# A change to a kernel

A Trainium2 kernel in raw Bass. Each change is traced through the code before it is run; then its result is given, and at the end why.

## The inputs

From the reference program:

~~~python
D_MODEL = 1024
BATCH = 1
SEQ = 256
DEPTH = 2
DEC_BATCH = 8
DEC_SEQ = 8
PAST_LEN = 2048
PAGE_SIZE = 128
D_MIX = 2 * D_MODEL
HG_WIDTH = D_MIX // 2
HG_KDIM = 128
HG_HEADS = HG_WIDTH // HG_KDIM
HG_VDIM = HG_WIDTH // HG_HEADS
HG_CHUNK = 32
LB_FLOOR = 1e-30
M_DINNER = D_MIX - HG_WIDTH
M_HEADDIM = 64
M_HEADS = M_DINNER // M_HEADDIM
M_DSTATE = 128
M_GROUPS = 2
CONV_W = 4
CONV_DIM = M_DINNER + 2 * M_GROUPS * M_DSTATE
M_CHUNK = 64
DT_MIN = 0.001
DT_MAX = 0.1
D_FF = 2816
EPS = 1e-6
PROJ_SIZES = (HG_HEADS * HG_KDIM, HG_HEADS * HG_KDIM, HG_HEADS * HG_VDIM, HG_HEADS * HG_VDIM, M_DINNER, CONV_DIM, M_HEADS)
D_PROJ = sum(PROJ_SIZES)
PROJ_SPLITS = tuple(int(s) for s in np.cumsum(PROJ_SIZES)[:-1])
kernel_name = "hymba_hgrn2_mamba2_macaron_step"
_drawn_inputs = setup_inputs
def setup_inputs(seed: int = 0) -> dict:
    key = jax.random.key(seed)
    ks = jax.random.split(key, 24)
    f32 = jnp.float32
    def nrm(k, shape, fan):
        return jax.random.normal(k, shape, f32) * (fan ** -0.5)
    def gauss(k, shape, s=1.0):
        return jax.random.normal(k, shape, f32) * s
    dt = jnp.exp(jax.random.uniform(ks[9], (DEPTH, M_HEADS), f32) * (math.log(DT_MAX) - math.log(DT_MIN)) + math.log(DT_MIN))
    return {
        "x_prompt": gauss(ks[0], (BATCH, SEQ, D_MODEL)),
        "x_sample": gauss(ks[1], (DEC_BATCH, DEC_SEQ, D_MODEL)),
        "state_hgrn": gauss(ks[2], (DEPTH, DEC_BATCH, HG_HEADS, HG_KDIM, HG_VDIM), 0.5),
        "state_ssm": gauss(ks[3], (DEPTH, DEC_BATCH, M_HEADS, M_HEADDIM, M_DSTATE), 0.5),
        "state_conv": gauss(ks[4], (DEPTH, DEC_BATCH, CONV_W - 1, CONV_DIM)),
        "w_in": nrm(ks[5], (DEPTH, D_MODEL, D_PROJ), D_MODEL),
        "hg_lb_logits": gauss(ks[6], (DEPTH, HG_HEADS * HG_KDIM)),
        "conv_w": nrm(ks[7], (DEPTH, CONV_W, CONV_DIM), CONV_W),
        "conv_b": gauss(ks[8], (DEPTH, CONV_DIM), 0.02),
        "dt_bias": dt + jnp.log(-jnp.expm1(-dt)),
        "a_log": jnp.log(jax.random.uniform(ks[10], (DEPTH, M_HEADS), f32, minval=1.0, maxval=16.0)),
        "d_skip": 1.0 + gauss(ks[11], (DEPTH, M_HEADS), 0.1),
        "hg_norm_w": 1.0 + gauss(ks[12], (DEPTH, HG_WIDTH), 0.05),
        "ssm_norm_w": 1.0 + gauss(ks[13], (DEPTH, M_DINNER), 0.05),
        "w_out": nrm(ks[14], (DEPTH, D_MIX, D_MODEL), D_MIX),
        "ffn1_w_gate": nrm(ks[15], (DEPTH, D_MODEL, D_FF), D_MODEL),
        "ffn1_w_up": nrm(ks[16], (DEPTH, D_MODEL, D_FF), D_MODEL),
        "ffn1_w_down": nrm(ks[17], (DEPTH, D_FF, D_MODEL), D_FF),
        "ffn2_w_gate": nrm(ks[18], (DEPTH, D_MODEL, D_FF), D_MODEL),
        "ffn2_w_up": nrm(ks[19], (DEPTH, D_MODEL, D_FF), D_MODEL),
        "ffn2_w_down": nrm(ks[20], (DEPTH, D_FF, D_MODEL), D_FF),
        "norm_gain": 1.0 + gauss(ks[21], (DEPTH, 6, D_MODEL), 0.05),
    }
def setup_inputs(seed=0):
    import zlib
    import numpy as np
    out = dict(_drawn_inputs(seed))
    spreads = {}
    factors = {}
    for name, (base, spread) in spreads.items():
        noise = np.random.default_rng([zlib.crc32(name.encode()), seed]).standard_normal(out[name].shape)
        drawn = base * np.exp(spread * noise) if base else spread * noise
        out[name] = __import__('jax').numpy.asarray(drawn.astype(out[name].dtype))
    for name, factor in factors.items():
        out[name] = (out[name] * factor).astype(out[name].dtype)
    return out
~~~

## The kernel

This version passes the check below. Parts that the changes do not touch are left out, as marked.

~~~python
from contextlib import ExitStack
import concourse.bass as bass
from concourse import mybir
F32 = mybir.dt.float32
F32R = mybir.dt.float32r
I32 = mybir.dt.int32
U8 = mybir.dt.uint8
ACT = mybir.ActivationFunctionType
ALU = mybir.AluOpType
ds = bass.ds
P = 128
LAYERS = 2
D = 1024
DT_ = D // P
SEQ = 256
NB, SL = 8, 8
NS = NB * SL
T = SEQ + NS
FF = 2816
FT = FF // P
KD = 128
HH_ = 8
HG = 4
MH, HD = 16, 64
PAIRS = MH // 2
CT = 12
CW = 4
PADP = CW - 1 + SEQ
PADS = CW - 1 + SL
XBW = PADP + NB * PADS
# ... lines 31 to 36 left out
UNIT = 2048
U_UP1 = 0
U_DOWN1 = U_UP1 + FT
U_IN = U_DOWN1 + FT // 2
U_OUT = U_IN + 26
U_UP2 = U_OUT + 8
U_DOWN2 = U_UP2 + FT
UNITS = U_DOWN2 + FT // 2
LEVELS = (1, 2, 4, 8, 16, 32, 64)
SLOT_HEADS = (2, 1, 1)
# ... lines 47 to 51 left out
TILES = ((0, 128), (128, 128), (256, 64))
TURNS = (0, 2, 1)
SPARE = ((0, 0, 192), (1, 192, 128))
ROWS = ((slice(0, 128), slice(0, 2)), (slice(0, 64), slice(2, 3)))
class Signal:
    def __init__(self, ctx, nc, name, per_layer, before=0):
        self.sem = ctx.enter_context(nc.semaphore(name))
        self.per_layer, self.before = per_layer, before
    def after(self, l, n):
        return l * self.per_layer + (n + self.before)
# ... lines 62 to 64 left out
def build(nc, a, o, ctx):
    base = (nc.sbuf_base + 31) // 32 * 32
    top = nc.sbuf_usable_end
    def place(name, shape, dtype, at):
        size = 4 if dtype in (F32, F32R, I32) else 1
        n = size
        for s in shape[1:]:
            n *= s
        assert at + n <= top, (name, at + n, top)
        return nc.alloc_sbuf_tensor_at(name, shape, dtype, offset=at), (at + n + 31) // 32 * 32
    at = base
    X, at = place("X", [P, DT_, T], F32, at)
    at_xh = at
    XH, at = place("XH", [P, DT_, T], F32R, at)
    at_xl = at
    XL, at = place("XL", [P, DT_, T], F32R, at)
    at_hh = at
    HH, at = place("HH", [P, FT, T], F32R, at)
    at_hl = at
    HL, at = place("HL", [P, FT, T], F32R, at)
    RAW, at = place("RAW", [P, 2, UNIT], F32, at)
    WH, at = place("WH", [P, 2, UNIT], F32R, at)
    WL, at = place("WL", [P, 2, UNIT], F32R, at)
    IDENT, at = place("IDENT", [P, P], F32, at)
    ONES, at = place("ONES", [P, P], F32, at)
    TRI, at = place("TRI", [P, P], F32, at)
    USTR, at = place("USTR", [P, P], F32, at)
    TRI8, at = place("TRI8", [NS, NS], F32, at)
# ... lines 93 to 98 stand in the diff
    EPST, at = place("EPST", [P, 1], F32, at)
    FREE, at = place("FREE", [P, 1], F32, at)
    FREEV, at = place("FREEV", [P, 1], F32, at)
    ROOT, at = place("ROOT", [P, T], F32, at)
    RINV, at = place("RINV", [P, T], F32, at)
    WDT, at = place("WDT", [P, DT_, MH], F32, at)
# ... lines 105 to 111 stand in the diff
    PROWB, e = place("PROWB", [48, LAYERS, P], F32, e)
    IT, e = place("IT", [P, P], I32, e)
# ... lines 114 to 119 left out
    FB, e = place("FB", [NS, 2, NB], F32, e)
# ... lines 121 to 132 left out
    PRE1, _ = place("PRE1", [P, HG, T], F32, at_hh + 8 * T * 4)
    KF1, _ = place("KF1", [P, HG, T], F32, at_hh + 12 * T * 4)
    QF1, _ = place("QF1", [P, HG, T], F32, at_hl + 8 * T * 4)
    VF1, _ = place("VF1", [P, HG, T], F32, at_hl + 12 * T * 4)
    GO1, _ = place("GO1", [P, HG, T], F32, at_hl + 4 * T * 4)
# ... lines 138 to 140 left out
    SQO, _ = place("SQO", [P, HG, T], F32, at_w)
    RTO, _ = place("RTO", [P, T], F32, at_w + HG * T * 4)
    VF0, e = place("VF0", [P, HG, T], F32, e)
    PROJ = ((PRE0, KF0, QF0, VF0, GO0), (PRE1, KF1, QF1, VF1, GO1))
# ... lines 145 to 157 left out
    at_acc = e
    ACC, e = place("ACC", [P, 2, 4, XBW], F32, e)
    XC, e = place("XC", [P, CT, T], F32, e)
    Z, _ = place("Z", [P, PAIRS, T], F32, at_hl + 8 * T * 4)
    at_dtx = e
    DTX, e = place("DTX", [P, 3, MH * HD], F32, e)
    BTOK, e = place("BTOK", [P, 3, 2 * P], F32, e)
    GM, em = place("GM", [P, 3, 2, P], F32, at_hh + tail + NB * KD * 4)
    assert em <= at_hl
# ... lines 167 to 173 stand in the diff
    CO, _ = place("CO", [27, CT * P], F32, at_hh + 8 * T * 4)
# ... lines 175 to 190 stand in the diff
    def gain(i, k):
        return PAR[:, C_GAIN + 8 * i + k:C_GAIN + 8 * i + k + 1]
    def col(c):
        return PAR[:, c:c + 1]
    def sig(name, per_layer=0, before=0):
        return Signal(ctx, nc, name, per_layer, before)
# ... lines 197 to 205 left out
    const_step = sig("const_step")
# ... lines 207 to 209 left out
    unit_done = sig("unit_done", UNITS, 2)
# ... lines 211 to 248 left out
    hs_stored = tuple(sig(f"hs_stored{s}", 2 * 16 * n, 16) for s, n in enumerate(SLOT_HEADS))
# ... lines 250 to 263 left out
    wdt_in = sig("wdt_in", 16)
    dtp_ready = sig("dtp_ready", 1)
# ... lines 266 to 272 stand in the diff
    pads_ready = sig("pads_ready", 3)
    xb_ready = sig("xb_ready", 12)
# ... lines 275 to 279 left out
    csturn_ready = sig("csturn_ready", 1)
    co_ready = sig("co_ready", 1)
    co_stored = sig("co_stored", 32)
    xturn_ready = sig("xturn_ready", 3)
    dtx_ready = sig("dtx_ready", 3)
# ... lines 285 to 297 stand in the diff
    hts_turned = sig("hts_turned", PAIRS)
    hts_ready = sig("hts_ready", PAIRS)
    y_ready = sig("y_ready", PAIRS)
    y2_ready = sig("y2_ready", PAIRS)
# ... lines 302 to 308 stand in the diff
    yz_ready = sig("yz_ready", 2)
    sqs_ready = sig("sqs_ready", 2)
# ... lines 311 to 313 left out
    ysn_ready = sig("ysn_ready", PAIRS)
# ... lines 315 to 320 left out
    def unit(u0, i=None, step=2):
        if i is None:
            return u0 % 2, u0, u0 // 2
        return u0 % 2, i * step + u0, i * (step // 2) + u0 // 2
    @block.sync
    def _(sp):
# ... lines 327 to 346 left out
        def fetch_columns(l, w, u, c0):
            slot, n, _ = u
            sp.wait_ge(lo_ready.sem, lo_ready.after(l, n) + (1 - 2))
            src = w[ds(l, 1), :, ds(c0, 256)].rearrange("o (k p) c -> p (o k) c", p=P)
            sp.dma_start(RAW[:, slot, :].rearrange("p (k c) -> p k c", c=256), src).then_inc(raw_landed[slot].sem, 16)
        def fetch_rows(l, w, u, r0):
            slot, n, _ = u
            sp.wait_ge(lo_ready.sem, lo_ready.after(l, n) + (1 - 2))
            src = w[ds(l, 1), ds(r0, 256), :].rearrange("o (k p) c -> p (o k) c", p=P)
            sp.dma_start(RAW[:, slot, :].rearrange("p (k c) -> p k c", c=D), src).then_inc(raw_landed[slot].sem, 16)
        def ffn(l, up, down, g, u_, d):
            for j in range(FT // 2):
                fetch_columns(l, a[g], unit(up, j), j * 256)
                fetch_columns(l, a[u_], unit(up + 1, j), j * 256)
            for j in range(5):
# ... lines 362 to 367 stand in the diff
                for c, c0 in enumerate((COL_F, COL_Q, COL_V, COL_GO)):
                    for s in range(2):
                        fetch_columns(l, a["w_in"], unit(U_IN + 2 * c + s, g, 8), g * 512 + (c0 + 256 * s))
            for first, n, c0 in ((U_IN + 16, 3, COL_X), (U_IN + 22, 2, COL_Z)):
# ... lines 372 to 380 stand in the diff
            dst = (o["y_prompt"][0][n * P:(n + 1) * P, :] if n < 2 else o["y_sample"].rearrange("b t d -> (b t) d"))
            sp.dma_start(dst, YROW[0:TILES[n][1], n, :]).then_inc(y_stored.sem, 16)
        sp.wait_ge(y_stored.sem, 48)
    @block.gpsimd
    def _(pool):
        nc.gpsimd.iota(IT[:], pattern=[[1, P]], base=0, channel_multiplier=0).then_inc(iota_done.sem, 1)
        nc.gpsimd.iota(IS[:], pattern=[[0, P]], base=0, channel_multiplier=1).then_inc(iota_done.sem, 1)
        nc.gpsimd.iota(IBK[:], pattern=[[-SL, NB]], base=0, channel_multiplier=1).then_inc(iota_done.sem, 1)
        def blocked(src, n):
            return (src.rearrange("p (o v) -> p o v", o=1).broadcast_to([NS, NB, n]),
                    BLK[:].rearrange("p (b o) -> p b o", o=1).broadcast_to([NS, NB, n]))
        def hgrn(l, g):
# ... lines 393 to 401 left out
            for h in range(HG):
# ... lines 403 to 413 left out
                nc.gpsimd.tensor_tensor(
# ... lines 415 to 420 stand in the diff
                                    ONES[:, 0:1].rearrange("p (a b) -> p a b", a=1).broadcast_to([P, CT, 3]),
                                    ALU.mult).then_inc(cs_ready.sem, 1)
# ... lines 423 to 429 stand in the diff
                pool.wait_ge(dtx_ready.sem, dtx_ready.after(l, j + 1))
                nc.gpsimd.tensor_tensor(
                    WX[0:tn, n, :].rearrange("p (h d) -> p h d", d=HD),
# ... lines 433 to 444 stand in the diff
                nc.gpsimd.tensor_tensor(SR[:, par], SG[:, par],
                                        RINV[:].rearrange("p (o t) -> p o t", o=1).broadcast_to([P, 2, T]),
# ... lines 447 to 458 left out
    def _(act):
        def copy(out, in_, scale=1.0):
            return nc.scalar.activation(out, in_, ACT.Copy, scale=scale)
# ... lines 462 to 469 left out
        for n, (t0, tn) in enumerate(TILES):
# ... lines 471 to 587 left out
        def hgrn(l, g):
# ... lines 589 to 633 left out
            if g == 1:
                act.wait_ge(hs_stored[2].sem, hs_stored[2].after(l, 16))
            copy(HH[:, 4 * g:4 * g + 4, :], SQO[:]).then_inc(ohh_ready.sem, 1)
        def softplus(l):
            for f in range(2):
                for r, n in ROWS:
                    if f == 0:
                        act.wait_ge(dt_step.sem, dt_step.after(l, 4))
                        nc.scalar.activation(DTW[r, 2, n], DTW[r, 1, n], ACT.Exp).then_inc(dt_exp.sem, 1)
# ... lines 643 to 658 stand in the diff
            conv_silu(l, 0)
# ... lines 660 to 663 left out
            gate(l, 3)
# ... lines 665 to 677 stand in the diff
                tn = TILES[n][1]
                act.wait_ge(xturn_ready.sem, xturn_ready.after(l, j + 1))
                copy(BTOK[0:tn, n, :], PS[0:tn, 5 if j == 1 else 2, 0:2 * P]).then_inc(btok_ready.sem, 1)
            act.wait_ge(ht1p_ready.sem, ht1p_ready.after(l, 1))
            copy(HT1[:].rearrange("p (g c) -> p g c", g=2), PS[:, 0:2, :]).then_inc(ht1_ready.sem, 1)
            act.wait_ge(csturn_ready.sem, csturn_ready.after(l, 1))
            copy(CO[:].rearrange("p (b c) -> p b c", b=3), PS[0:27, 5:8, :]).then_inc(co_ready.sem, 1)
# ... lines 685 to 710 stand in the diff
            split_hi(l, unit(U_OUT + 2))
            split_hi(l, unit(U_OUT + 3))
# ... lines 713 to 717 left out
            for c in range(4):
                act.wait_ge(ysn_ready.sem, ysn_ready.after(l, 2 * c + 2))
                copy(HH[:, 8 + 2 * c:10 + 2 * c, :], Z[:, 2 * c:2 * c + 2]).then_inc(yh_ready.sem, 1)
            for s in ms_stored + sp_stored:
                act.wait_ge(s.sem, s.after(l, s.per_layer))
# ... lines 723 to 749 left out
        for n, (t0, tn) in enumerate(TILES):
# ... lines 751 to 753 left out
    def _(dve):
        V = nc.vector
        def split_lo(l, u):
            slot, n, _ = u
# ... lines 758 to 778 left out
        dve.wait_ge(const_step.sem, 8)
        V.scalar_tensor_tensor(TRI8[:], FIX[0:NS, 0:NS], 8.0, TRI[0:NS, 0:NS], ALU.is_lt, ALU.mult).then_inc(const_step.sem, 1)
        V.scalar_tensor_tensor(USTR8[:], FIX[0:NS, 0:NS], 8.0, USTR[0:NS, 0:NS], ALU.is_lt, ALU.mult).then_inc(const_step.sem, 1)
        V.tensor_tensor(FIT[:], FIX[:], TRI[:], ALU.mult).then_inc(const_step.sem, 1)
        dve.wait_ge(const_step.sem, 11)
        for i in range(8):
            V.tensor_scalar(FGE[:, i], FIT[:], float(1 << i), None, ALU.is_ge).then_inc(const_step.sem, 1)
        dve.wait_ge(const_step.sem, 19)
        V.tensor_copy(MASK[:, 0], IDENT[:]).then_inc(const_step.sem, 1)
        V.tensor_tensor(MASK[:, 1:8], FGE[:, 0:7], FGE[:, 1:8], ALU.subtract).then_inc(const_step.sem, 1)
        V.tensor_scalar(FB[:, 0], IBK[:], 0.0, None, ALU.is_ge).then_inc(const_step.sem, 1)
        V.tensor_scalar(FB[:, 1], IBK[:], float(SL), None, ALU.is_ge).then_inc(const_step.sem, 1)
# ... lines 791 to 796 stand in the diff
        pa = PS[:, 6, 0:2 * NROW_A].rearrange("p (l c) -> p l c", l=2)
# ... lines 798 to 805 left out
        V.tensor_tensor(LBW[:, 3], LBW[:, 0], LBW[:, 2], ALU.subtract).then_inc(lb_step.sem, 1)
        V.tensor_tensor(LBW[:, 4], LBW[:, 1], LBW[:, 2], ALU.subtract).then_inc(lb_step.sem, 1)
# ... lines 808 to 850 left out
        def post_norm(l, i, last_unit, then=None):
# ... lines 852 to 859 left out
            def add(c):
# ... lines 861 to 912 left out
        def decays(l, g):
            pre, kf = PROJ[g][0:2]
            dve.wait_ge(fsig_ready.sem, fsig_ready.after(l, g * 4 + 4))
            for h in range(HG):
                w = [col(g * 4 + (b + h)) for b in (C_OML, C_LBF)]
                V.tensor_scalar(pre[:, h], pre[:, h], w[0], w[1], ALU.mult, ALU.add).then_inc(fk_ready.sem, 1)
                V.tensor_scalar(kf[:, h], kf[:, h], w[0], None, ALU.mult).then_inc(fk_ready.sem, 1)
# ... lines 920 to 928 left out
        def hgrn(l, g):
            PRE, KF, QF, _, GO = PROJ[g]
# ... lines 931 to 936 left out
            for i, m in enumerate(LEVELS, 1):
                w1, w2 = halves(W[:, i % 2], m)
                k1, _ = halves(KF[:], m)
                _, q2 = halves(QF[:], m)
                s1, _ = halves(SUF[:], m)
# ... lines 942 to 1004 left out
        def dt_rest(l):
            def step(k, f):
                dve.wait_ge(dt_step.sem, dt_step.after(l, 2 * k))
                for r, n in ROWS:
                    f(r, n).then_inc(dt_step.sem, 1)
# ... lines 1010 to 1014 left out
            step(6, lambda r, n: V.scalar_tensor_tensor(DTW[r, 3, n], DTW[r, 1, n], 0.0, DTW[r, 3, n], ALU.is_equal, ALU.add))
            step(7, lambda r, n: V.tensor_tensor(DTW[r, 3, n], DTW[r, 3, n], DTW[r, 2, n], ALU.mult))
            step(8, lambda r, n: V.scalar_tensor_tensor(DTT[r, n], DTW[r, 0, n], 0.0, DTW[r, 3, n], ALU.max, ALU.add))
# ... lines 1018 to 1042 stand in the diff
                b = 3 if j == 1 else 0
                V.tensor_tensor(DTX[0:tn, n, :].rearrange("p (h d) -> p h d", d=HD),
                                PS[0:tn, b:b + 2, :].rearrange("p b (h d) -> p (b h) d", d=HD),
                                DTT[0:tn, n, :].rearrange("p (h o) -> p h o", o=1).broadcast_to([tn, MH, HD]),
                                ALU.mult).then_inc(dtx_ready.sem, 1)
                dve.wait_ge(g_ready.sem, g_ready.after(l, j + 1))
                tri = TRI if n < 2 else TRI8
                V.tensor_tensor(GM[0:tn, n, :, 0:tn], PS[0:tn, 6 + j % 2, 0:2 * P].rearrange("p (g t) -> p g t", g=2)[:, :, 0:tn],
                                tri[:].rearrange("p (o t) -> p o t", o=1).broadcast_to([tn, 2, tn]), ALU.mult).then_inc(gm_ready.sem, 1)
# ... lines 1052 to 1087 stand in the diff
                V.tensor_tensor(Z[:, 4 * g:4 * g + 4], XC[:, 4 * g:4 * g + 4], Z[:, 4 * g:4 * g + 4], ALU.mult).then_inc(yz_ready.sem, 1)
            split_lo(l, unit(U_OUT + 2))
            split_lo(l, unit(U_OUT + 3))
# ... lines 1091 to 1095 left out
            for c in range(4):
                dve.wait_ge(yh_ready.sem, yh_ready.after(l, c + 1))
                V.tensor_tensor(HL[:, 8 + 2 * c:10 + 2 * c, :], Z[:, 2 * c:2 * c + 2], HH[:, 8 + 2 * c:10 + 2 * c, :].bitcast(F32),
                                ALU.subtract).then_inc(yl_ready.sem, 1)
# ... lines 1100 to 1129 left out
    def _(pe):
        pe.wait_ge(consts_done.sem, 1)
        pe.wait_ge(x_rows_in.sem, 32)
        for n, (t0, tn) in enumerate(TILES):
# ... lines 1134 to 1143 left out
        for _ in range(2):
# ... lines 1145 to 1150 left out
        def by_columns(l, u, banks, arriving=None):
            slot, n, _ = u
# ... lines 1153 to 1159 left out
        def by_rows(l, u, k, first=False, last_=False):
            slot, n, _ = u
# ... lines 1162 to 1168 left out
        def stat(l, n, sem, per_tile, bank=0):
# ... lines 1170 to 1204 left out
        def turn(src, n, bank, sem):
            t0, tn = TILES[n]
# ... lines 1207 to 1319 left out
        def mamba(l):
            for j in range(1, 4):
# ... lines 1322 to 1326 left out
                by_columns(l, unit(U_IN + 22 + j), (b, b + 1))
            pe.wait_ge(ohg_ready.sem, ohg_ready.after(l, 8))
# ... lines 1329 to 1360 stand in the diff
                    pe.wait_ge(gm_ready.sem, gm_ready.after(l, 1))
                for k in range(10):
                    c = (k % 4) * P
                    q = pe.transpose(PS[0:tn, (b + k // 4) if k < 8 else bb, c:c + P], XC[:, k, t0:t0 + tn], IDENT[:])
# ... lines 1365 to 1369 left out
            pe.wait_ge(wx_ready.sem, wx_ready.after(l, 1))
# ... lines 1371 to 1375 left out
            pe.wait_ge(btok_ready.sem, btok_ready.after(l, 3))
            pe.wait_ge(cs_ready.sem, cs_ready.after(l, 2))
            for c in range(CT):
                q = pe.transpose(PS[0:27, 5 + c // 4, (c % 4) * P:(c % 4 + 1) * P], CS[:, c, :], IDENT[:])
            q.then_inc(csturn_ready.sem, 1)
            pe.wait_ge(co_ready.sem, co_ready.after(l, 1))
            pe.wait_ge(wx_ready.sem, wx_ready.after(l, 3))
# ... lines 1383 to 1424 stand in the diff
            by_rows(l, unit(U_OUT + 1), 2)
            pe.wait_ge(sqs_ready.sem, sqs_ready.after(l, 2))
            for g in range(2):
                for b, t, n in SPARE:
                    for k in range(4):
                        q = pe.matmul(PS[:, b + 4 * g, T:T + n], ONES[:], SQS[:, 4 * g + k, t:t + n], start=False, stop=(k == 3),
# ... lines 1431 to 1475 left out
~~~

## The check

Each version is built for the chip and then run in the instruction-level simulator with its race detector on. The run must end, and the outputs must be finite and agree with the reference within bounds. A version can fail by a data race, a semaphore race, a deadlock, NaN or inf, wrong values, a read of memory that it has not written, or a refusal by the build. The simulator fills memory that was never written with NaN and refuses most reads of bytes that still belong to an earlier tile.

## Change 1, to the kernel above

~~~diff
--- before.py
+++ after.py
@@ -93,6 +93,7 @@
     USTR8, at = place("USTR8", [NS, NS], F32, at)
     MASK, at = place("MASK", [P, 8, P], U8, at)
     BLK, at = place("BLK", [NS, NB], F32, at)
+    BLK4, at = place("BLK4", [NS, NB // 2], F32, at)
     SEL, at = place("SEL", [P, HG, P], F32, at)
     PALL, at = place("PALL", [P, LAYERS, C_END], F32, at)
     PAR, at = place("PAR", [P, C_END], F32, at)
@@ -105,7 +106,8 @@
     DTT, at = place("DTT", [P, 3, MH], F32, at)
     DTW, at = place("DTW", [P, 5, 3, MH], F32, at)
     AT, at = place("AT", [P, 3, MH], F32, at)
-    REM, at = place("REM", [P, 3, MH], F32, at)
+    REM, at = place("REM", [P, 4, MH], F32, at)
+    CUMS, at = place("CUMS", [P, 3, MH], F32, at)
     arena = at
     XROW, e = place("XROW", [P, 3, D], F32, arena)
     PROWA, e = place("PROWA", [NROW_A, LAYERS, P], F32, e)
@@ -167,7 +169,9 @@
     CROW, ec = place("CROW", [NB * 3 * 4, CT * P // 4], F32, at_hh + tail + (NB + HG) * KD * 4)
     assert ec <= at_hl
     CS, e2 = place("CS", [P, CT, 27], F32, at_acc)
-    SIN2, _ = place("SIN2", [P, NB, KD], F32, at_acc)
+    SIN2, e6 = place("SIN2", [P, NB, KD], F32, at_acc)
+    WXB, e6 = place("WXB", [P, MH * HD], F32, e6)
+    assert e6 <= at_acc + 2 * 4 * XBW * 4
     SIN = (SIN0, SIN1, SIN2)
     HSIN2 = [place(f"HSIN2{g}", [P, NB, KD], F32, at_hh + (4, 12)[g] * T * 4)[0] for g in range(2)]
     HSIN = [(SIN0, SIN1, s) for s in HSIN2]
@@ -175,16 +179,15 @@
     WX, e3 = place("WX", [P, 3, MH * HD], F32, at_xb)
     HT1, e3 = place("HT1", [P, MH * HD], F32, e3)
     assert e3 <= at_xb + CT * XBW * 4
-    L1, e4 = place("L1", [P, 2, 2, P], F32, at_xh)
-    L1S, e4 = place("L1S", [NS, 2, NS], F32, e4)
-    ST, e4 = place("ST", [P, 2, 2, P], F32, e4)
-    STS, e4 = place("STS", [NS, 2, NS], F32, e4)
+    ST, e4 = place("ST", [P, 2, 2, 2, P], F32, at_xh)
+    STS, e4 = place("STS", [NS, 2, 2, NS], F32, e4)
     EC, e4 = place("EC", [P, 2, T], F32, e4)
     Y2, e4 = place("Y2", [P, T], F32, e4)
     SP, e4 = place("SP", [P, 2, P], F32, e4)
     assert e4 <= at_xl
     HTS, e5 = place("HTS", [P, NB, P], F32, at_xl)
-    BMK, e5 = place("BMK", [NS, NB, P], F32, e5)
+    BMK, e5 = place("BMK", [NS, NB // 2, P], F32, e5)
+    CUMT, e5 = place("CUMT", [32 + MH, T], F32, e5)
     assert e5 <= at_hh
     SQS, _ = place("SQS", [P, PAIRS, T], F32, at_xb)
     PS = ctx.enter_context(nc.psum_tensor("PS", [P, 8, 512], F32))
@@ -266,7 +269,8 @@
     dt_step = sig("dt_step", 20)
     dt_exp = sig("dt_exp", 4)
     remp_ready = sig("remp_ready", 1)
-    rem_ready = sig("rem_ready", 2)
+    rem_ready = sig("rem_ready", 3)
+    cum_ready = sig("cum_ready", 4)
     crow_in = sig("crow_in", 16)
     cturn_ready = sig("cturn_ready", 1)
     zeros_ready = sig("zeros_ready", 1)
@@ -285,13 +289,13 @@
     btok_ready = sig("btok_ready", 3)
     g_ready = sig("g_ready", 3)
     gm_ready = sig("gm_ready", 3)
-    wx_ready = sig("wx_ready", 3)
+    wx_ready = sig("wx_ready", 4)
     bmk_ready = sig("bmk_ready", 2)
     ht1p_ready = sig("ht1p_ready", 1)
     ht1_ready = sig("ht1_ready", 1)
-    l1_ready = sig("l1_ready", 2 * PAIRS)
+    span_ready = sig("span_ready", 2 * PAIRS)
     seg_ready = sig("seg_ready", PAIRS)
-    e_ready = sig("e_ready", 3 * PAIRS)
+    e_ready = sig("e_ready", 4 * PAIRS)
     st_ready = sig("st_ready", 2 * PAIRS)
     ms_in = tuple(sig(f"ms_in{s}", 16 * n) for s, n in enumerate((3, 3, 2)))
     ms_stored = tuple(sig(f"ms_stored{s}", 16 * n, 16) for s, n in enumerate((3, 3, 2)))
@@ -302,7 +306,8 @@
     ydone = sig("ydone", PAIRS)
     ystep = sig("ystep", 2 * PAIRS)
     supd_ready = sig("supd_ready", PAIRS)
-    spc_ready = sig("spc_ready", PAIRS)
+    sfin_ready = sig("sfin_ready", PAIRS)
+    sdecayed = sig("sdecayed", PAIRS)
     spn_ready = sig("spn_ready", PAIRS)
     ssm_new = sig("ssm_new", PAIRS)
     sp_stored = (sig("sp_stored0", 4 * 16, 16), sig("sp_stored1", 4 * 16, 16))
@@ -362,6 +367,18 @@
                 fetch_rows(l, a[d], unit(down, j), j * 512)
                 fetch_rows(l, a[d], unit(down + 1, j), j * 512 + 256)
             fetch_rows(l, a[d], unit(down + 10), 10 * 256)
+        def ssm_state_in(l, i):
+            sp.wait_ge(ms_stored[i % 3].sem, ms_stored[i % 3].after(l, i // 3 * 16))
+            sp.dma_start(SIN[i % 3][:],
+                         a["state_ssm"][ds(l, 1), :, 2 * i:2 * i + 2].rearrange("o b h p n -> (h p) (o b) n")
+                         ).then_inc(ms_in[i % 3].sem, 16)
+        def ssm_states_out(l, i):
+            sp.wait_ge(spn_ready.sem, spn_ready.after(l, i + 1))
+            sp.dma_start(o["ssm_prompt"][ds(l, 1), 0, 2 * i:2 * i + 2].rearrange("o h p n -> (o h p) n"),
+                         SP[:, i % 2, :]).then_inc(sp_stored[i % 2].sem, 16)
+            sp.wait_ge(ssm_new.sem, ssm_new.after(l, i + 1))
+            sp.dma_start(o["ssm_sample"][ds(l, 1), :, 2 * i:2 * i + 2].rearrange("o b h p n -> (h p) (o b) n"),
+                         SIN[i % 3][:]).then_inc(ms_stored[i % 3].sem, 16)
         for l in range(LAYERS):
             ffn(l, U_UP1, U_DOWN1, "ffn1_w_gate", "ffn1_w_up", "ffn1_w_down")
             for g in range(2):
@@ -372,9 +389,22 @@
                 for i in range(n):
                     for s in range(2):
                         fetch_columns(l, a["w_in"], unit(first + s, i), i * 512 + (c0 + 256 * s))
-            for i in range(4):
+            for s in hs_stored:
+                sp.wait_ge(s.sem, s.after(l, s.per_layer))
+            ssm_state_in(l, 0)
+            ssm_state_in(l, 1)
+            for i in range(2):
                 fetch_rows(l, a["w_out"], unit(U_OUT, i), i * 512)
                 fetch_rows(l, a["w_out"], unit(U_OUT + 1, i), i * 512 + 256)
+            sp.wait_ge(csturn_ready.sem, csturn_ready.after(l, 1))
+            ssm_state_in(l, 2)
+            for i in range(PAIRS):
+                ssm_states_out(l, i)
+                if i + 3 < PAIRS:
+                    ssm_state_in(l, i + 3)
+            for i in range(2):
+                fetch_rows(l, a["w_out"], unit(U_OUT + 4, i), i * 512 + 1024)
+                fetch_rows(l, a["w_out"], unit(U_OUT + 5, i), i * 512 + 1280)
             ffn(l, U_UP2, U_DOWN2, "ffn2_w_gate", "ffn2_w_up", "ffn2_w_down")
         for n in range(3):
             sp.wait_ge(yout_ready.sem, n + 1)
@@ -415,6 +445,10 @@
                     s[:], s[:],
                     PROJ[g][0][:, h, SEQ + SL - 1:T:SL].rearrange("p (b o) -> p b o", o=1).broadcast_to([P, NB, KD]),
                     ALU.mult).then_inc(decayed.sem, 1)
+        def blocked_keys(g):
+            nc.gpsimd.tensor_tensor(
+                BMK[:], BTOK[0:NS, 2, g * P:(g + 1) * P].rearrange("p (o v) -> p o v", o=1).broadcast_to([NS, NB // 2, P]),
+                BLK4[:].rearrange("p (b o) -> p b o", o=1).broadcast_to([NS, NB // 2, P]), ALU.mult).then_inc(bmk_ready.sem, 1)
         def mamba(l):
             pool.wait_ge(xc_ready.sem, xc_ready.after(l, 6))
             nc.gpsimd.tensor_tensor(CS[:, :, 0:3], XB[:, :, SEQ:PADP],
@@ -423,7 +457,7 @@
             nc.gpsimd.tensor_copy(
                 CS[:, :, 3:27].rearrange("p c (b j) -> p c b j", j=3),
                 XB[:, :, PADP:].rearrange("p c (b j) -> p c b j", j=PADS)[:, :, :, SL:]).then_inc(cs_ready.sem, 1)
-            pool.wait_ge(rem_ready.sem, rem_ready.after(l, 2))
+            pool.wait_ge(rem_ready.sem, rem_ready.after(l, 3))
             pool.wait_ge(cs_ready.sem, cs_ready.after(l, 2))
             for j, n in enumerate(TURNS):
                 tn = TILES[n][1]
@@ -433,12 +467,22 @@
                     DTX[0:tn, n, :].rearrange("p (h d) -> p h d", d=HD),
                     REM[0:tn, n, :].rearrange("p (h o) -> p h o", o=1).broadcast_to([tn, MH, HD]),
                     ALU.mult).then_inc(wx_ready.sem, 1)
-            for g in range(2):
-                pool.wait_ge(btok_ready.sem, btok_ready.after(l, 3))
-                if g:
+            nc.gpsimd.tensor_tensor(
+                WXB[:].rearrange("p (h d) -> p h d", d=HD), DTX[:, 0, :].rearrange("p (h d) -> p h d", d=HD),
+                REM[:, 3, :].rearrange("p (h o) -> p h o", o=1).broadcast_to([P, MH, HD]), ALU.mult).then_inc(wx_ready.sem, 1)
+            pool.wait_ge(btok_ready.sem, btok_ready.after(l, 3))
+            blocked_keys(0)
+            for i in range(PAIRS):
+                pool.wait_ge(hts_turned.sem, hts_turned.after(l, i + 1))
+                pool.wait_ge(e_ready.sem, e_ready.after(l, 4 * i + 4))
+                s = SIN[i % 3]
+                nc.gpsimd.tensor_tensor(
+                    s[:], s[:],
+                    EC[:, i % 2, SEQ + SL - 1:T:SL].rearrange("p (b o) -> p b o", o=1).broadcast_to([P, NB, P]),
+                    ALU.mult).then_inc(sdecayed.sem, 1)
+                if i == 3:
                     pool.wait_ge(supd_ready.sem, supd_ready.after(l, 4))
-                nc.gpsimd.tensor_tensor(BMK[:], *blocked(BTOK[0:NS, 2, g * P:(g + 1) * P], P),
-                                        ALU.mult).then_inc(bmk_ready.sem, 1)
+                    blocked_keys(1)
         def ffn(l, f):
             def pair(j, par):
                 pool.wait_ge(sg_ready.sem, sg_ready.after(l, j) + 1)
@@ -643,16 +687,7 @@
                     else:
                         act.wait_ge(dt_exp.sem, dt_exp.after(l, 2))
                         nc.scalar.activation(DTW[r, 3, n], DTW[r, 2, n], ACT.Ln, bias=1.0).then_inc(dt_exp.sem, 1)
-        def ssm_state_in(l, i):
-            act.wait_ge(ms_stored[i % 3].sem, ms_stored[i % 3].after(l, i // 3 * 16))
-            act.dma_start(SIN[i % 3][:],
-                          a["state_ssm"][ds(l, 1), :, 2 * i:2 * i + 2].rearrange("o b h p n -> (h p) (o b) n")
-                          ).then_inc(ms_in[i % 3].sem, 16)
         def mamba(l):
-            for s in hs_stored:
-                act.wait_ge(s.sem, s.after(l, s.per_layer))
-            ssm_state_in(l, 0)
-            ssm_state_in(l, 1)
             act.wait_ge(ohl_ready.sem, ohl_ready.after(l, 2))
             gate(l, 1)
             newest_tap(l, 1)
@@ -665,13 +700,25 @@
             act.wait_ge(remp_ready.sem, remp_ready.after(l, 1))
             for k, (r, n) in enumerate(ROWS):
                 nc.scalar.activation(REM[r, n], PS[r, 1, 0:48].rearrange("p (n h) -> p n h", h=MH)[:, n], ACT.Exp).then_inc(rem_ready.sem, 1)
+            nc.scalar.activation(REM[:, 3], PS[:, 1, 48:64], ACT.Exp).then_inc(rem_ready.sem, 1)
+            for r in (slice(0, MH), slice(32, 32 + MH)):
+                copy(CUMT[r, :], PS[r, 0, 0:T]).then_inc(cum_ready.sem, 1)
+            for r, n in ROWS:
+                copy(CUMS[r, n], PS[r, 1, 64:112].rearrange("p (n h) -> p n h", h=MH)[:, n]).then_inc(cum_ready.sem, 1)
             def decays(i):
+                act.wait_ge(span_ready.sem, span_ready.after(l, 2 * i + 1))
+                nc.scalar.activation(ST[:, i % 2].rearrange("p n h t -> p (n h t)"), ST[:, i % 2].rearrange("p n h t -> p (n h t)"), ACT.Exp
+                                     ).then_inc(e_ready.sem, 1)
+                act.wait_ge(span_ready.sem, span_ready.after(l, 2 * i + 2))
+                nc.scalar.activation(STS[:, i % 2].rearrange("p h t -> p (h t)"), STS[:, i % 2].rearrange("p h t -> p (h t)"), ACT.Exp
+                                     ).then_inc(e_ready.sem, 1)
                 act.wait_ge(seg_ready.sem, seg_ready.after(l, i + 1))
-                if i:
-                    act.wait_ge(y_ready.sem, y_ready.after(l, i))
-                nc.scalar.activation(ST[:].rearrange("p n h t -> p (n h t)"), PS[:, 4, :], ACT.Exp).then_inc(e_ready.sem, 1)
-                nc.scalar.activation(STS[:].rearrange("p h t -> p (h t)"), PS[0:NS, 5, 0:P], ACT.Exp).then_inc(e_ready.sem, 1)
-                nc.scalar.activation(EC[:, i % 2], PS[:, 5, P:P + T], ACT.Exp).then_inc(e_ready.sem, 1)
+                if i > 1:
+                    act.wait_ge(ystep.sem, ystep.after(l, 2 * i - 2))
+                    act.wait_ge(sdecayed.sem, sdecayed.after(l, i - 1))
+                for h in range(2):
+                    r = slice(HD * h, HD * h + HD)
+                    nc.scalar.activation(EC[r, i % 2], PS[r, 4 + h, 0:T], ACT.Exp).then_inc(e_ready.sem, 1)
             decays(0)
             conv_silu(l, 2)
             for j, n in enumerate(TURNS):
@@ -685,26 +732,16 @@
             act.wait_ge(co_ready.sem, co_ready.after(l, 1))
             act.dma_start(o["conv_prompt"][ds(l, 1), 0].rearrange("o j c -> (o j) c"), CO[0:3, :]).then_inc(co_stored.sem, 16)
             act.dma_start(o["conv_sample"][ds(l, 1)].rearrange("o b j c -> (o b j) c"), CO[3:27, :]).then_inc(co_stored.sem, 16)
-            ssm_state_in(l, 2)
-            def states_out(i):
-                act.wait_ge(spn_ready.sem, spn_ready.after(l, i + 1))
-                act.dma_start(o["ssm_prompt"][ds(l, 1), 0, 2 * i:2 * i + 2].rearrange("o h p n -> (o h p) n"),
-                              SP[:, i % 2, :]).then_inc(sp_stored[i % 2].sem, 16)
-                act.wait_ge(ssm_new.sem, ssm_new.after(l, i + 1))
-                act.dma_start(o["ssm_sample"][ds(l, 1), :, 2 * i:2 * i + 2].rearrange("o b h p n -> (h p) (o b) n"),
-                              SIN[i % 3][:]).then_inc(ms_stored[i % 3].sem, 16)
             for i in range(PAIRS):
+                if i + 1 < PAIRS:
+                    decays(i + 1)
                 act.wait_ge(hts_turned.sem, hts_turned.after(l, i + 1))
                 if i:
                     act.wait_ge(y2_ready.sem, y2_ready.after(l, i))
                 copy(HTS[:].rearrange("p (c b) n -> p c (b n)", c=2), PS[:, 6:8, :]).then_inc(hts_ready.sem, 1)
-                if i:
-                    states_out(i - 1)
-                if i + 1 < PAIRS:
-                    decays(i + 1)
-                if i and i + 2 < PAIRS:
-                    ssm_state_in(l, i + 2)
-            states_out(PAIRS - 1)
+                act.wait_ge(sfin_ready.sem, sfin_ready.after(l, i + 1))
+                act.wait_ge(sp_stored[i % 2].sem, sp_stored[i % 2].after(l, i // 2 * 16))
+                copy(SP[:, i % 2], PS[:, 1, 0:P]).then_inc(spn_ready.sem, 1)
             for g in range(2):
                 act.wait_ge(yz_ready.sem, yz_ready.after(l, g + 1))
                 nc.scalar.activation(SQS[:, 4 * g:4 * g + 4], Z[:, 4 * g:4 * g + 4], ACT.Square).then_inc(sqs_ready.sem, 1)
@@ -791,6 +828,9 @@
         for h in range(HG):
             V.tensor_scalar(SEL[:, h], IS[:], 32.0 * h, None, ALU.is_equal).then_inc(const_step.sem, 1)
         dve.wait_ge(const_step.sem, 23 + HG)
+        for h in range(2):
+            r, c = slice(32 * h, 32 * h + 32), slice(4 * h, 4 * h + 4)
+            V.tensor_tensor(BLK4[r], FB[r, 0, c], FB[r, 1, c], ALU.subtract).then_inc(const_step.sem, 1)
         V.tensor_tensor(BLK[:], FB[:, 0], FB[:, 1], ALU.subtract).then_inc(consts_done.sem, 1)
         dve.wait_ge(params_in.sem, 16 * 12)
         dve.wait_ge(params_turned.sem, 1)
@@ -1018,25 +1058,25 @@
             step(9, lambda r, n: V.tensor_tensor(
                 AT[r, n], DTT[r, n],
                 PAR[r, C_A:C_A + MH].rearrange("p (o h) -> p o h", o=1).broadcast_to([r.stop, n.stop - n.start, MH]), ALU.mult))
-        def masked_a(l, i):
-            if i:
-                dve.wait_ge(seg_ready.sem, seg_ready.after(l, i))
-            V.tensor_tensor(L1[:], USTR[:].rearrange("p (n h s) -> p n h s", n=1, h=1).broadcast_to([P, 2, 2, P]),
-                            AT[:, 0:2, 2 * i:2 * i + 2].rearrange("p n (h o) -> p n h o", o=1).broadcast_to([P, 2, 2, P]),
-                            ALU.mult).then_inc(l1_ready.sem, 1)
-            V.tensor_tensor(L1S[:], USTR8[:].rearrange("p (h s) -> p h s", h=1).broadcast_to([NS, 2, NS]),
-                            AT[0:NS, 2, 2 * i:2 * i + 2].rearrange("p (h o) -> p h o", o=1).broadcast_to([NS, 2, NS]),
-                            ALU.mult).then_inc(l1_ready.sem, 1)
+        def spans(l, i):
+            dve.wait_ge(seg_ready.sem, seg_ready.after(l, i + 1))
+            if i == 0:
+                dve.wait_ge(cum_ready.sem, cum_ready.after(l, 4))
+            if i > 1:
+                dve.wait_ge(y_ready.sem, y_ready.after(l, i - 1))
+            for n, (t0, tn) in enumerate(TILES):
+                for h in range(2):
+                    q = V.tensor_scalar(ST[:, i % 2, n, h] if n < 2 else STS[:, i % 2, h], PS[0:tn, 4 + h, t0:t0 + tn],
+                                        CUMS[0:tn, n, 2 * i + h:2 * i + h + 1], 0.0, ALU.subtract, ALU.min)
+                if n:
+                    q.then_inc(span_ready.sem, 1)
         def mamba(l):
             split_lo(l, ahead(unit(U_IN + 23)))
             for q in (1, 2):
                 for j in range(3):
                     older_tap(l, q, j)
-                    if q == 2 and j == 0:
-                        dve.wait_ge(unit_done.sem, unit_done.after(l, U_IN + 26))
-                        dve.wait_ge(dt_step.sem, dt_step.after(l, 20))
-                        masked_a(l, 0)
                 split_lo(l, ahead(unit(U_IN + 23 + q)))
+            spans(l, 0)
             for j, n in enumerate(TURNS):
                 tn = TILES[n][1]
                 dve.wait_ge(xturn_ready.sem, xturn_ready.after(l, j + 1))
@@ -1052,36 +1092,31 @@
             dve.wait_ge(gm_ready.sem, gm_ready.after(l, 3))
             def weigh(i):
                 g = i // 4
-                dve.wait_ge(e_ready.sem, e_ready.after(l, 3 * i + 3))
-                V.tensor_tensor(ST[:], ST[:], GM[:, 0:2, g:g + 1, :].broadcast_to([P, 2, 2, P]), ALU.mult).then_inc(st_ready.sem, 1)
-                V.tensor_tensor(STS[:], STS[:], GM[0:NS, 2, g:g + 1, 0:NS].broadcast_to([NS, 2, NS]), ALU.mult).then_inc(st_ready.sem, 1)
+                dve.wait_ge(e_ready.sem, e_ready.after(l, 4 * i + 1))
+                s = ST[:, i % 2]
+                V.tensor_tensor(s, s, GM[:, 0:2, g:g + 1, :].broadcast_to([P, 2, 2, P]), ALU.mult).then_inc(st_ready.sem, 1)
+                dve.wait_ge(e_ready.sem, e_ready.after(l, 4 * i + 2))
+                s = STS[:, i % 2]
+                V.tensor_tensor(s, s, GM[0:NS, 2, g:g + 1, 0:NS].broadcast_to([NS, 2, NS]), ALU.mult).then_inc(st_ready.sem, 1)
             weigh(0)
-            masked_a(l, 1)
             for i in range(PAIRS):
+                if i + 1 < PAIRS:
+                    spans(l, i + 1)
                 dve.wait_ge(y_ready.sem, y_ready.after(l, i + 1))
                 V.scalar_tensor_tensor(XC[:, i], XC[:, i], col(C_DSK + i), PS[:, 0, 0:T], ALU.mult, ALU.add).then_inc(ystep.sem, 1)
-                dve.wait_ge(sp_stored[i % 2].sem, sp_stored[i % 2].after(l, i // 2 * 16))
-                V.tensor_copy(SP[:, i % 2], PS[:, 0, T:T + P]).then_inc(spc_ready.sem, 1)
-                if i + 2 < PAIRS:
-                    masked_a(l, i + 2)
                 if i + 1 < PAIRS:
                     weigh(i + 1)
                 dve.wait_ge(y2_ready.sem, y2_ready.after(l, i + 1))
+                dve.wait_ge(e_ready.sem, e_ready.after(l, 4 * i + 4))
                 if i:
                     dve.wait_ge(ydone.sem, ydone.after(l, i))
                 V.tensor_tensor(Y2[:, P:T], PS[:, 1, P:T], EC[:, i % 2, P:T], ALU.mult).then_inc(ystep.sem, 1)
-                dve.wait_ge(spc_ready.sem, spc_ready.after(l, i + 1))
-                V.scalar_tensor_tensor(SP[:, i % 2], SP[:, i % 2], EC[:, i % 2, SEQ - 1:SEQ], PS[:, 1, 0:P],
-                                       ALU.mult, ALU.add).then_inc(spn_ready.sem, 1)
+                dve.wait_ge(sdecayed.sem, sdecayed.after(l, i + 1))
+                dve.wait_ge(supd_ready.sem, supd_ready.after(l, i + 1))
+                s = SIN[i % 3][:].rearrange("p (c b) n -> p c (b n)", c=2)
+                V.tensor_tensor(s, s, PS[:, 2:4, :], ALU.add).then_inc(ssm_new.sem, 1)
                 dve.wait_ge(ystep.sem, ystep.after(l, 2 * i + 2))
                 V.tensor_tensor(XC[:, i, P:T], XC[:, i, P:T], Y2[:, P:T], ALU.add).then_inc(ydone.sem, 1)
-                dve.wait_ge(supd_ready.sem, supd_ready.after(l, i + 1))
-                s = SIN[i % 3]
-                for b in range(NB):
-                    e = SEQ + SL * b + SL - 1
-                    q = V.scalar_tensor_tensor(s[:, b], s[:, b], EC[:, i % 2, e:e + 1], PS[:, 2 + b // 4, (b % 4) * P:(b % 4 + 1) * P],
-                                               ALU.mult, ALU.add)
-                q.then_inc(ssm_new.sem, 1)
             dve.wait_ge(z_ready.sem, z_ready.after(l, 4))
             dve.wait_ge(ydone.sem, ydone.after(l, PAIRS))
             for g in range(2):
@@ -1329,32 +1364,36 @@
             pe.wait_ge(dt_step.sem, dt_step.after(l, 20))
             for n, (t0, tn) in enumerate(TILES):
                 u = USTR if n < 2 else USTR8
-                q = pe.matmul(PS[0:tn, 1, n * MH:(n + 1) * MH], u[:], AT[0:tn, n, :], start=True, stop=True)
+                pe.matmul(PS[0:tn, 1, n * MH:(n + 1) * MH], u[:], AT[0:tn, n, :], start=True, stop=True)
+            pe.matmul(PS[:, 1, 3 * MH:4 * MH], USTR[:], AT[:, 0, :], start=True, stop=False)
+            pe.matmul(PS[:, 1, 3 * MH:4 * MH], ONES[:], AT[:, 1, :], start=False, stop=True)
+            for n, (t0, tn) in enumerate(TILES):
+                tri = TRI if n < 2 else TRI8
+                pe.matmul(PS[0:tn, 1, (4 + n) * MH:(5 + n) * MH], tri[:], AT[0:tn, n, :], start=True, stop=True)
+                for r in range(2):
+                    q = pe.matmul(PS[32 * r:32 * r + MH, 0, t0:t0 + tn], AT[0:tn, n, :], tri[:], start=True, stop=True)
             q.then_inc(remp_ready.sem, 1)
-            def segment_sums(i):
-                pe.wait_ge(l1_ready.sem, l1_ready.after(l, 2 * i + 2))
+            def running_sums(i):
                 if i:
-                    pe.wait_ge(e_ready.sem, e_ready.after(l, 3 * i))
+                    pe.wait_ge(span_ready.sem, span_ready.after(l, 2 * i))
+                    pe.wait_ge(e_ready.sem, e_ready.after(l, 4 * i))
                 for h in range(2):
-                    for n in range(2):
-                        pe.matmul(PS[:, 4, (2 * n + h) * P:(2 * n + h + 1) * P], L1[:, n, h], TRI[:], start=True, stop=True)
-                    pe.matmul(PS[0:NS, 5, h * NS:(h + 1) * NS], L1S[:, h], TRI8[:], start=True, stop=True)
-                for n, (t0, tn) in enumerate(TILES):
-                    tri = TRI if n < 2 else TRI8
-                    for h in range(2):
-                        q = pe.matmul(PS[HD * h:HD * h + HD, 5, P + t0:P + t0 + tn],
-                                      AT[0:tn, n, 2 * i + h:2 * i + h + 1].broadcast_to([tn, HD]), tri[:], start=True, stop=True)
+                    r = slice(32 * h, 32 * h + MH)
+                    c = 32 * h + 2 * i + h
+                    q = pe.matmul(PS[:, 4 + h, 0:T], IDENT[r, c:c + 1].broadcast_to([MH, P]), CUMT[r, :], start=True, stop=True)
                 q.then_inc(seg_ready.sem, 1)
             pe.wait_ge(z_ready.sem, z_ready.after(l, 4))
-            segment_sums(0)
+            pe.wait_ge(cum_ready.sem, cum_ready.after(l, 4))
+            running_sums(0)
             pe.wait_ge(xc_ready.sem, xc_ready.after(l, 6))
             pe.wait_ge(z_ready.sem, z_ready.after(l, 4))
-            pe.wait_ge(rem_ready.sem, rem_ready.after(l, 2))
+            pe.wait_ge(rem_ready.sem, rem_ready.after(l, 3))
             for j, n in enumerate(TURNS):
                 t0, tn = TILES[n]
                 b, bb = (3, 5) if j == 1 else (0, 2)
-                if j == 0:
-                    pe.wait_ge(e_ready.sem, e_ready.after(l, 3))
+                if j == 1:
+                    pe.wait_ge(span_ready.sem, span_ready.after(l, 2))
+                    pe.wait_ge(e_ready.sem, e_ready.after(l, 4))
                 if j == 2:
                     pe.wait_ge(dtx_ready.sem, dtx_ready.after(l, 1))
                     pe.wait_ge(btok_ready.sem, btok_ready.after(l, 1))
@@ -1383,42 +1422,47 @@
             for i in range(PAIRS):
                 g = i // 4
                 cc = slice(i * P, (i + 1) * P)
+                if i + 1 < PAIRS:
+                    running_sums(i + 1)
                 pe.wait_ge(st_ready.sem, st_ready.after(l, 2 * i + 2))
                 if i:
-                    pe.wait_ge(spc_ready.sem, spc_ready.after(l, i))
+                    pe.wait_ge(ystep.sem, ystep.after(l, 2 * i - 1))
                 else:
                     pe.wait_ge(ht1_ready.sem, ht1_ready.after(l, 1))
-                for h in range(2):
-                    for n, (t0, tn) in enumerate(TILES):
+                for n, (t0, tn) in enumerate(TILES):
+                    for h in range(2):
                         c = (2 * i + h) * HD
-                        pe.matmul(PS[HD * h:HD * h + HD, 0, t0:t0 + tn], DTX[0:tn, n, c:c + HD],
-                                  ST[:, n, h] if n < 2 else STS[:, h], start=True, stop=True)
-                pe.matmul(PS[:, 0, T:T + P], WX[:, 0, cc], BTOK[:, 0, g * P:(g + 1) * P], start=True, stop=True
-                          ).then_inc(y_ready.sem, 1)
+                        q = pe.matmul(PS[HD * h:HD * h + HD, 0, t0:t0 + tn], DTX[0:tn, n, c:c + HD],
+                                      ST[:, i % 2, n, h] if n < 2 else STS[:, i % 2, h], start=True, stop=True)
+                q.then_inc(y_ready.sem, 1)
                 pe.wait_ge(ms_in[i % 3].sem, ms_in[i % 3].after(l, (i // 3 + 1) * 16))
                 if i:
                     pe.wait_ge(hts_ready.sem, hts_ready.after(l, i))
                 for b in range(NB):
                     q = pe.transpose(PS[:, 6 + b // 4, (b % 4) * P:(b % 4 + 1) * P], SIN[i % 3][:, b], IDENT[:])
                 q.then_inc(hts_turned.sem, 1)
-                if i + 1 < PAIRS:
-                    segment_sums(i + 1)
-                pe.wait_ge(hts_ready.sem, hts_ready.after(l, i + 1))
                 if i:
                     pe.wait_ge(spn_ready.sem, spn_ready.after(l, i))
-                pe.matmul(PS[:, 1, P:SEQ], HT1[:, cc], XC[:, 10 + g, P:SEQ], start=True, stop=True)
-                for b in range(NB):
-                    t = SEQ + SL * b
-                    pe.matmul(PS[:, 1, t:t + SL], HTS[:, b], XC[:, 10 + g, t:t + SL], start=True, stop=True)
-                pe.matmul(PS[:, 1, 0:P], WX[:, 1, cc], BTOK[:, 1, g * P:(g + 1) * P], start=True, stop=True
-                          ).then_inc(y2_ready.sem, 1)
+                else:
+                    pe.wait_ge(wx_ready.sem, wx_ready.after(l, 4))
+                pe.matmul(PS[:, 1, 0:P], WXB[:, cc], BTOK[:, 0, g * P:(g + 1) * P], start=True, stop=False)
+                pe.matmul(PS[:, 1, 0:P], WX[:, 1, cc], BTOK[:, 1, g * P:(g + 1) * P], start=False, stop=True
+                          ).then_inc(sfin_ready.sem, 1)
                 pe.wait_ge(bmk_ready.sem, bmk_ready.after(l, g + 1))
                 if i:
                     pe.wait_ge(ssm_new.sem, ssm_new.after(l, i))
                 for b in range(2):
-                    q = pe.matmul(PS[:, 2 + b, :], WX[0:NS, 2, cc], BMK[:, 4 * b:4 * b + 4, :].rearrange("p b n -> p (b n)"),
-                                  start=True, stop=True)
+                    r = slice(32 * b, 32 * b + 32)
+                    q = pe.matmul(PS[:, 2 + b, :], WX[r, 2, cc], BMK[r].rearrange("p b n -> p (b n)"), start=True, stop=True)
                 q.then_inc(supd_ready.sem, 1)
+                pe.wait_ge(hts_ready.sem, hts_ready.after(l, i + 1))
+                if i:
+                    pe.wait_ge(ystep.sem, ystep.after(l, 2 * i))
+                pe.matmul(PS[:, 1, P:SEQ], HT1[:, cc], XC[:, 10 + g, P:SEQ], start=True, stop=True)
+                for b in range(NB):
+                    t = SEQ + SL * b
+                    q = pe.matmul(PS[:, 1, t:t + SL], HTS[:, b], XC[:, 10 + g, t:t + SL], start=True, stop=True)
+                q.then_inc(y2_ready.sem, 1)
             pe.wait_ge(ohl_ready.sem, ohl_ready.after(l, 2))
             pe.wait_ge(ssm_new.sem, ssm_new.after(l, PAIRS))
             by_rows(l, unit(U_OUT), 0, first=True)
~~~

### Trace

1. The diff, in order.
 - New SBUF: `BLK4` [64,4]; `REM` grows to [P,4,16]; `CUMS` [P,3,16].
 - `WXB` (4096 B) after `SIN2` at `at_acc`; in XH, `L1`/`L1S` go and `ST`, `STS` double; in XL, `BMK` halves and `CUMT` [48,320] arrives.
 - Semaphores: `rem_ready` 3, `cum_ready` 4, `wx_ready` 4, `span_ready` 16, `e_ready` 32, `sfin_ready` and `sdecayed` for `spc_ready` and `l1_ready`.
 - SP: state loads and stores move here from ACT; the U_OUT fetches are split 4 + 4.
 - Pool: `blocked_keys`, `WXB`, in-place decay of `SIN`.
 - ACT: `REM[:,3]`, `CUMT`, `CUMS`, three-stage `decays`, copy of `SP` out of bank 1.
 - DVE: `BLK4`, `spans` from banks 4/5, the new pair loop.
 - PE: running sums in banks 0/1, `running_sums` in 4/5, pair order now y, turn, sfin, supd, y2.

2. Space. XH holds 8·320·4 = 10240 B. ST 4096 + STS 1024 + EC 2560 + Y2 1280 + SP 1024 = 9984, fits. XL: 4096 + 2048 + 1280 = 7424, fits. `WXB` ends at 8192 against 2·4·347·4 = 11104. The main-area growth is 32 + 64 + 192 B; that total cannot be formed.

3. Do the early writes into XH/XL hit live projection operands? `masked_a` used to wait for `unit_done` at U_IN+26; that wait is gone. `CUMT` is written after `remp_ready`, and `ST` after `seg_ready`. Both are incremented by PE matmuls behind the last `by_columns(l, unit(U_IN + 22 + j)...)`, and the Trainium skill's TensorE page states that matmuls start and complete in program order. Closed.

4. Arithmetic. `tri` as stationary gives CUMS[s] = sum of a over k≤s; `AT` as stationary gives the same sums by row in CUMT. For t≥s, `PS - CUMS` is the old segment sum; for t<s it is positive, clipped by `ALU.min` to 0, exp gives 1, and GM masks it. `IDENT[r, c:c+1]` with c = 32h+2i+h picks row 32h+2i+h of CUMT, head 2i+h; i=7, h=1 gives head 15. `REM[:,3]` adds the suffix of tile 0 and all of tile 1, so `WXB` carries the decay formerly applied by `EC[..., SEQ-1]`. The `start=False` matmul directly follows its `start=True`. Values hold.

5. `BLK4`: rows 32–63, columns 0–3 take FB columns 4–7, so row p selects block p//8. The supd matmul over rows 32b..32b+31 fills bank 2+b with blocks 4b..4b+3. `BLK4` precedes the `consts_done` increment on DVE, a strict FIFO. `WXB` is read after `wx_ready.after(l, 4)`. CUMT rows 16–31 are never read. Closed.

6. Remp now writes bank 0 too. The bank numbers of the last z units and their waits are left out (lines 1322–1326), so its earlier readers cannot be traced. Later reuse is covered by `cum_ready` 4 before `running_sums(0)`.

7. Deadlock? Trip i=3: PE `running_sums(4)` needs span_ready 8 (spans(3), DVE trip 2) and e_ready 16 (decays(3), ACT trip 2). DVE spans(4) needs seg_ready 5 and y_ready 3. ACT decays(4) needs span_ready 10, ystep 6 (Y2 of trip 2) and sdecayed 3. PE supd(3) needs ssm_new 3; Pool waits supd_ready 4 only after sdecayed 4. At i=7 nothing asks for pair 8. SP loads pairs 0, 1, 2 first, then pair i+3 after storing pair i. Every wait points backwards. The bodies of `ahead` and `conv_silu` are left out, so the start of `spans(l, 0)` behind `split_lo` is not fully traced.

8. Slot reuse. `EC[i%2]` waits ystep 2i-2 (Y2 of i-2) and sdecayed i-1 (Pool of i-2). `ST[i%2]` waits y_ready i-1 (y of i-2). Banks 4/5: PE waits for spans and EC before rewriting; ACT reads them for EC after span_ready 2i+2, so DVE and ACT do not meet there. Closed.

9. Bank 1 in the pair loop holds two regions: columns 0:128 (sfin, read by ACT) and 128:320 (y2, read by DVE). Is each PE write ordered against both readers? The sfin matmuls of trip i wait only for `spn_ready.after(l, i)`, the ACT copy of trip i-1. The DVE read `V.tensor_tensor(Y2[:, P:T], PS[:, 1, P:T], ...)` of trip i-1 is marked by ystep 2i.
 Before sfin, trip i of PE waits span_ready 2i+2, e_ready 4i+4, st_ready 2i+2, ystep 2i-1, ms_in and hts_ready i. The DVE signals among these come from spans(i), weigh(i) and the XC step of trip i-1, all in front of Y2(i-1). The waits `ssm_new.after(l, i)` and ystep 2i stand after sfin. So sfin(1) may write bank 1 while Y2(0) reads it.

10. The other direction, trip 0: PE issues sfin, supd, waits `hts_ready.after(l, 1)`, then writes y2 into bank 1. ACT increments hts_ready with the HTS copy and its next instruction, once sfin_ready 1 is there, is `copy(SP[:, i % 2], PS[:, 1, 0:P])`. sfin was issued before supd, so that copy normally starts just as PE begins y2. No wait on spn_ready 1 stands before y2(0); it comes only before sfin(1). PE writes bank 1 and ACT reads bank 1 with nothing ordering them, on all 128 partitions. Y2(0) on DVE is likewise unordered with that ACT copy.

11. Do disjoint columns save it? The Trainium skill's PSUM page says a collision is by bank and 32-partition quadrant: a TensorE write with a ScalarE or VectorE read of disjoint columns of one bank still raises the error, and two readers collide also. The former code put sfin and y2 behind one `spn_ready` wait, after every DVE read of bank 1; that wait covered both regions.

12. Other banks in the loop: bank 0 has y alone, now read only by the XC step, and PE waits ystep 2i-1. Banks 2/3 wait ssm_new i. Banks 6/7 wait hts_ready i. These close.

13. Weighing: values, space and waits otherwise hold as far as the printed lines go. The fault met first is in trip 0: ACT copies SP out of bank 1 while PE writes y2 into bank 1, made likely by both starting off the HTS copy. Next is sfin(1) against Y2(0). The bytes differ, so the forecast rests on bank conflicts being counted. Expected failure: a PSUM bank conflict.

Verdict before the run: it fails with a data race (chance of passing: 23 in 100).

### Result

The version failed with a data race.

~~~text
PsumBankConflict: PSUM bank conflict (core 0): PE WRITE(PS) and the earlier Activation READ(PS) both use PSUM bank 1, partitions 0-31, and nothing orders them: the earlier instruction is Activation instruction #251 and engine PE is only synchronized with Activation instructions through #250.
Prior Instruction I-1441 : ACT Activation wait:S[sp_stored0]>=16 out=[dt.float32@SP_140_set:[[256, 128], [1, 128]]] in=[dt.float32@PS_set+512:[[4096, 128], [1, 128]], 0, 1, 0] func=ActivationFunctionType.Copy  update:S[spn_ready]++1
Current Instruction I-7211 :  PE Matmult wait:S[hts_ready]>=1 out=[dt.float32@PS_set+640:[[4096, 128], [1, 128]]] in=[dt.float32@XC_122_set+3328:[[3840, 128], [1, 128]], dt.float32@HT1_135_set:[[1024, 128], [1, 128]]] start_tensor_calc=True stop_tensor_calc=True tile_size=(128, 128) tile_position=(0, 0) 
~~~

## Trying a fix

Step 10 found this: I-1441 is the copy of `SP` in trip 0, `PS_set+512` is bank 1, and I-7211 is y2's first matmul, waiting only for `hts_ready` 1. The patch also closes step 9's second pair, `sfin` of trip 1 against DVE's `Y2` of trip 0.

~~~diff
--- before.py
+++ after.py
@@ -1443,5 +1443,5 @@
                 q.then_inc(hts_turned.sem, 1)
                 if i:
-                    pe.wait_ge(spn_ready.sem, spn_ready.after(l, i))
+                    pe.wait_ge(ystep.sem, ystep.after(l, 2 * i))
                 else:
                     pe.wait_ge(wx_ready.sem, wx_ready.after(l, 4))
@@ -1457,6 +1457,5 @@
                 q.then_inc(supd_ready.sem, 1)
                 pe.wait_ge(hts_ready.sem, hts_ready.after(l, i + 1))
-                if i:
-                    pe.wait_ge(ystep.sem, ystep.after(l, 2 * i))
+                pe.wait_ge(spn_ready.sem, spn_ready.after(l, i + 1))
                 pe.matmul(PS[:, 1, P:SEQ], HT1[:, cc], XC[:, 10 + g, P:SEQ], start=True, stop=True)
                 for b in range(NB):
~~~

Bank 1 now alternates strictly: sfin, ACT's copy, y2, DVE's `Y2`, next sfin. The `spn_ready` wait also keeps the two readers apart. The copy needs only sfin and the store of pair i-2, and `Y2` of trip i-1 needs only earlier PE work, so no cycle appears. Semaphore counts and space are unchanged. The remaining risk is a second fault behind the pair loop or in layer 1, where lines are left out. Chance of passing: 85 in 100.

The patched version passed the check.

The pass confirms that the two waits leave no unordered bank 1 access that the check finds, in either layer; no chip ran the patched version. They cure the fault by ordering accesses that the bank rule forbids to overlap; the `ystep` hunk was not tested alone. The forecast's "needs only sfin" is too narrow: ACT's copy also follows `decays(i + 1)` and the HTS copy. Likewise "only earlier PE work": `Y2` also needs `e_ready` from ACT.

## Why change 1 failed

A signal raised by an engine's preceding instruction says nothing about the read that follows it. Disjoint columns do not help: by the Trainium skill's PSUM page a conflict counts per bank and 32-partition quadrant. Before the change DVE did both reads of bank 1, and PE waited for the previous trip's `spn_ready` ahead of both writes. On silicon an overlap would raise `PSUM_COLLISION`, and the reader would mostly get wrong data; whether the two overlap on a chip was not tried.

The trace in hindsight. The verdict before the run was right. Step 10 decided it by naming the pair that the message reports, and step 11 gave the bank rule that makes disjoint columns useless as a defence. Step 4 is too broad for the sample tile: its sums run within blocks of 8, so across blocks `PS - CUMS` is neither the old segment sum nor of one sign; `ALU.min` still keeps it at or below 0 and the `TRI8` mask in GM removes it, so the values hold. The counts in steps 2, 7 and 9 hold on recount. Step 6 and the end of step 7 rest on left-out lines; the patched version's pass shows only that the simulator meets no fault there. The second fault of step 9, sfin(1) against Y2(0), is real in the code but was not reached; in the patched version sfin waits for ystep 2i, so it is closed without having been seen to fail.

To carry over. When a PSUM read moves to another engine, or one bank's writes are split into two groups, check every write of that bank against every reader's completion signal, and readers on different engines against each other, by bank and quadrant; a semaphore raised by the reader's preceding instruction does not cover the read.
